# A change to a kernel

A Trainium2 kernel in Tile. Each change is traced through the code before it is run; then its result is given, and at the end why.

## The inputs

From the reference program:

~~~python
D_MODEL = 1024
BATCH = 1
SEQ = 1024
DEPTH = 1
DEC_BATCH = 8
DEC_SEQ = 1
PAST_LEN = 8192
PAGE_SIZE = 128
D_SSM = D_MODEL // 2
GROUP = 16
N_GROUPS = D_SSM // GROUP
P_STATE = 64
D_CONV = D_MODEL // 2
CONV_W = 31
D_FF = -(-8 * D_MODEL // (3 * 256)) * 256
D_IN = D_SSM + 2 * D_CONV + 2 * D_MODEL
DT_MIN = 1e-3
DT_MAX = 1e-1
EPS = 1e-6
kernel_name = "s5_conformer_gated_hybrid_step"
_first_inputs = setup_inputs
_narrow_inputs = setup_inputs
~~~

The reference program's inputs, by name, type and shape:

~~~text
x_prompt: float32 [1, 1024, 1024]
x_sample: float32 [8, 1, 1024]
state_ssm_re: float32 [1, 8, 32, 64]
state_ssm_im: float32 [1, 8, 32, 64]
state_conv: float32 [1, 8, 30, 512]
g_mix: float32 [1, 1024]
w_in: float32 [1, 1024, 3584]
ssm_a_re: float32 [1, 32, 64]
ssm_a_im: float32 [1, 32, 64]
ssm_log_dt: float32 [1, 32]
ssm_b_re: float32 [1, 32, 64, 16]
ssm_b_im: float32 [1, 32, 64, 16]
ssm_c_re: float32 [1, 32, 16, 64]
ssm_c_im: float32 [1, 32, 16, 64]
ssm_d: float32 [1, 512]
w_glu: float32 [1, 512, 2048]
conv_w: float32 [1, 31, 512]
conv_b: float32 [1, 512]
conv_ln_g: float32 [1, 512]
conv_ln_b: float32 [1, 512]
w_pw: float32 [1, 512, 1024]
w_out: float32 [1, 1024, 1024]
g_ffn: float32 [1, 1024]
w_ff_in: float32 [1, 1024, 5632]
w_ff_out: float32 [1, 2816, 1024]
g_final: float32 [1024]
~~~

## The kernel

This version passes the check below. Parts that the changes do not touch are left out, as marked.

~~~python
from contextlib import ExitStack
import concourse.bass as bass
import concourse.tile as tile
from concourse import mybir
from concourse.masks import make_identity
from concourse._compat import with_exitstack
F32 = mybir.dt.float32
F32R = mybir.dt.float32r
I32 = mybir.dt.int32
AF = mybir.ActivationFunctionType
ALU = mybir.AluOpType
MUL, ADD, SUB, MAXI, MINI = ALU.mult, ALU.add, ALU.subtract, ALU.max, ALU.min
P = 128
D = 1024
G = 32
NS = 64
TOK = 1032
MAGIC = 12582912.0
SIN_C = (-0.1666666716337204, 0.00833333283662796, -0.00019841086759697646,
         2.7536436846276047e-06, -2.4079518823327817e-08)
EXP_C = (1.0, 0.5, 0.1666666716337204, 0.04166635125875473, 0.008333282545208931,
         0.0013941391371190548, 0.0001990792661672458)
TWO_PI = (6.28125, 0.0019354820251464844, -1.7484555314695172e-07)
LN2 = (0.693145751953125, 1.428606765330187e-06)
PI = 3.1415927410125732
GELU_A = 1.5957691216057308
GELU_B = 0.07135481627159509
class S5:
    def __init__(self, tc, pool, ps, ins, ident, zi, zd):
        self.tc, self.nc, self.sp, self.ps = tc, tc.nc, pool, ps
        self.ident, self.zi, self.zd = ident, zi, zd
        self.tp = self.bp = None
        (self.sre, self.sim, self.a_re, self.a_im, self.log_dt, self.b_re, self.b_im,
         self.c_re, self.c_im, self.d) = ins
    def t(self, shape, name, tag=None, bufs=1, dt=F32):
        if name[0] == "~":
            return self.tp.tile(shape, dt, name=name[1:], tag=name[1:], bufs=bufs)
        return (self.sp if self.bp is None else self.bp).tile(shape, dt, name=name, tag=tag or name, bufs=bufs)
    def exp(self, out, x, n):
        V = self.nc.vector
# ... lines 41 to 55 left out
    def cmul(self, o_re, o_im, ar, ai, br, bi, shape):
        V = self.nc.vector
# ... lines 58 to 71 left out
    def load_a(self, dma):
        self.an = self.t([G, 2, 2, NS], "~an")
        self.ldt = self.t([P, G], "~ldt")
        dma.dma_start(self.ldt, self.log_dt[0:1, :].to_broadcast([P, G]))
        for i, a in enumerate((self.a_re, self.a_im)):
            dma.dma_start(self.an[:, i], a[0][:, None, :].to_broadcast([G, 2, NS]))
    def load_b(self, dma):
        self.cn = []
        for i, c in enumerate((self.c_re, self.c_im)):
            t = self.t([P, 4, 2, NS], "~cn", bufs=2)
            src = c[0].rearrange("(q g) c p -> (g c) q p", q=4)
            for r in range(2):
                dma.dma_start(t[:, :, r], src)
            self.cn.append(t)
        self.B = []
        for i, b in enumerate((self.b_re, self.b_im)):
            t = self.t([P, G, 16], f"B{i}")
            dma.dma_start(t[0:64], b[0].rearrange("g p c -> p g c"))
            dma.dma_start(t[64:128], t[0:64])
            self.B.append(t)
        self.dn = self.t([16, 512], "dn")
        dma.dma_start(self.dn, self.d[0:1, :].to_broadcast([16, 512]))
# ... lines 94 to 96 left out
    def prep(self):
        nc, V, A, T = self.nc, self.nc.vector, self.nc.scalar, self.nc.tensor
        ident = self.ident
        ps = self.ps.tile([P, 512], F32, name="pa", tag="ms")
# ... lines 101 to 104 left out
        are, aim = aa[:, 0], aa[:, 1]
# ... lines 106 to 147 left out
        pw = self.t([P, 2, 9, G], "pw")
        nc.gpsimd.memset(pw[:, 0, 0], 1.0)
        nc.gpsimd.memset(pw[:, 1, 0], 0.0)
        for k in range(4):
            for r in range(2):
# ... lines 153 to 175 left out
        for i in range(8):
            nc.gpsimd.tensor_copy(pr[:, :, i], pw[:, :, 7 - i])
        qq = self.t([P, 2, 8, G], "~qq")
        qb = [q2[:, r:r + 1].to_broadcast([P, 8, G]) for r in range(2)]
        self.cmul(qq[:, 0], qq[:, 1], pr[:, 0], pr[:, 1], qb[0], qb[1], [8, G])
        self.C1 = self.t([P, 8, G], "C1")
        self.C2 = self.t([P, 8, G], "C2")
        A.copy(self.C1[0:64], qq[0:64, 0])
        A.copy(self.C1[64:128], qq[64:128, 1])
        A.mul(self.C2[0:64], qq[0:64, 1], -1.0)
        A.copy(self.C2[64:128], qq[64:128, 0])
        self.D1 = self.t([P, 8, G], "D1")
        self.D2 = self.t([P, 8, G], "D2")
        A.copy(self.D1[0:64], pw[0:64, 0, 1:9])
        A.mul(self.D1[64:128], pw[64:128, 1, 1:9], -1.0)
        A.mul(self.D2[0:64], pw[0:64, 1, 1:9], -1.0)
        A.mul(self.D2[64:128], pw[64:128, 0, 1:9], -1.0)
        self.ei = self.t([P, 2, G], "ei")
        A.mul(self.ei[0:64, 0], pw[0:64, 1, 1], -1.0)
        A.copy(self.ei[64:128, 0], pw[64:128, 1, 1])
        ec = self.t([P, 2, 16, 16], "ec")
        es = self.t([P, 2, 16, 16], "es")
        self.ec, self.es = ec, es
        nc.gpsimd.memset(ec[:, :, :, 0:1], 1.0)
        nc.gpsimd.memset(es[:, :, :, 0:1], 0.0)
        tt = [self.t([P, 2, 16, 8], f"~dt{i}") for i in range(4)]
        cf = cs[:, :, 128:240].rearrange("p a (k g) -> p a k g", g=16)
        for k in range(4):
            w = 2 ** k
            if k < 3:
                cb, sb_ = (cf[:, r, k:k + 5:4][:, :, :, None].to_broadcast([P, 2, 16, w]) for r in range(2))
                es_ = slice(0, 2)
            else:
                cb, sb_ = (cf[:, r, k:k + 1][:, :, :, None].to_broadcast([P, 1, 16, w]) for r in range(2))
                es_ = slice(0, 1)
            lo, hi = slice(0, w), slice(w, 2 * w)
            ta, tb, tc_, td = (t[:, es_, :, 0:w] for t in tt)
            V.tensor_tensor(ta, ec[:, es_, :, lo], cb, MUL)
# ... lines 214 to 219 left out
        for i in range(2):
            ps = self.ps.tile([P, 512], F32, name="pc", tag="ms")
            for q_ in range(4):
                T.transpose(ps[:, q_ * P:(q_ + 1) * P], self.cn[i][:, q_].rearrange("p a s -> p (a s)"), ident)
            t = self.t([P, G, 16], f"CT{i}")
            A.copy(t.rearrange("p g c -> p (g c)"), ps)
            self.C.append(t)
        self.Cc = self.t([P, G, 16], "Cc")
        A.copy(self.Cc[0:64], self.C[0][0:64])
        A.mul(self.Cc[64:128], self.C[1][64:128], -1.0)
        V.tensor_tensor(self.dn.rearrange("p (g c) -> p g c", g=G),
                        self.dn.rearrange("p (g c) -> p g c", g=G),
                        ident[0:16, None, 0:16].to_broadcast([16, G, 16]), MUL)
        ps = self.ps.tile([P, 512], F32, name="ph", tag="ms")
# ... lines 234 to 237 left out
        self.h0 = self.t([P, 2, 8, G], "h0")
        A.copy(self.h0.rearrange("p r s g -> p (r s g)"), ps)
        self.xs = self.t([P, G, 8], "xs")
        self.hf = self.t([P, G], "hf")
    def coef(self, m):
        nc, V, A, T, SY = self.nc, self.nc.vector, self.nc.scalar, self.nc.tensor, self.nc.sync
        self.E, self.Q, self.cosi = [], [], []
        def build(out, s1, s2, k1, k2, gs):
            tmp = self.t([P, 4, 8, 16], "tmp", bufs=1)
            a = [s[:, gs, None, :].to_broadcast([P, 4, 8, 16]) for s in (s1, s2)]
            c = [k[:, :, gs].rearrange("p i g -> p g i")[:, :, :, None].to_broadcast([P, 4, 8, 16])
                 for k in (k1, k2)]
            V.tensor_tensor(out, a[0], c[0], MUL)
            V.tensor_tensor(tmp, a[1], c[1], MUL)
            V.tensor_tensor(out, out, tmp, ADD)
        pk = self.ps.tile([P, 512], F32, name="pk", tag="ms")
        for h in range(2):
            b = 2 * m + h
            gs = slice(4 * b, 4 * b + 4)
            W = self.t([P, 4, 8, 16], "W", bufs=1)
            build(W, self.B[0], self.B[1], self.C1, self.C2, gs)
            Wf = W.rearrange("p g i c -> p g (i c)")
            pe = self.ps.tile([P, 512], F32, name="pe", tag="ms")
            for g in range(4):
                T.transpose(pe[:, g * P:(g + 1) * P], Wf[:, g], self.ident)
                T.matmul(pk[:, 64 * h + g * 16:64 * h + (g + 1) * 16], Wf[:, g], self.Cc[:, 4 * b + g],
                         start=True, stop=False)
                T.matmul(pk[:, 64 * h + g * 16:64 * h + (g + 1) * 16], self.zd,
                         self.dn[:, (4 * b + g) * 16:(4 * b + g + 1) * 16], start=False, stop=True)
            E = self.t([P, 4, P], "E", bufs=2)
            A.copy(E.rearrange("p g s -> p (g s)"), pe)
            self.E.append(E)
        kv = self.t([P, 8, 16], "kv", bufs=1)
        A.copy(kv.rearrange("p g c -> p (g c)"), pk[:, :128])
        self.M = [self.t([P, 4, 8, 16], "M", bufs=3) for _ in range(2)]
        for h in range(2):
            nc.gpsimd.tensor_copy(self.M[h][:, :, 7], kv[:, 4 * h:4 * h + 4])
        for q in range(2):
            pm = self.ps.tile([P, 512], F32, name="pm", tag="ms")
            ks = range(4 * q, 4 * q + 4) if q == 0 else range(4, 7)
            for i, k in enumerate(ks):
                s = 7 - k
                T.matmul(pm[:, i * P:(i + 1) * P], self.zi[:, 16 * s:16 * s + P],
                         kv.rearrange("p g c -> p (g c)"), start=True, stop=True)
            n = len(ks)
            pv = pm[:, :n * P].rearrange("p (k g c) -> p g k c", k=n, g=8)
            for h in range(2):
                A.copy(self.M[h][:, :, 4 * q:4 * q + n], pv[:, 4 * h:4 * h + 4])
        pc = self.t([P, 3, 4, 8, 16], "pc", bufs=1)
        sl = slice(4 * m, 4 * m + 4)
        e1 = [e[:, 0, sl, None, :].to_broadcast([P, 4, 8, 16]) for e in (self.ec, self.es)]
        e2 = [e[:, 1, sl, 0:8][:, :, :, None].to_broadcast([P, 4, 8, 16]) for e in (self.ec, self.es)]
        V.tensor_tensor(pc[:, 0], e1[0], e2[0], MUL)
        V.tensor_tensor(pc[:, 2], e1[1], e2[1], MUL)
# ... lines 292 to 295 left out
        A.mul(pc[:, 2], pc[:, 1], -1.0)
        pv = pc.rearrange("p s (b i) x y -> p s b (i x y)", i=2)
        for h in range(2):
            b = 2 * m + h
            gs = slice(4 * b, 4 * b + 4)
            t = self.t([P, 2, 4, P], "cosi", bufs=2)
            for hi_ in range(2):
                d = t[:, :, 2 * hi_:2 * hi_ + 2].rearrange("p s i n -> p s (i n)")
                SY.dma_start(d[0:64], pv[64 * hi_:64 * hi_ + 64, 0:2, h])
                SY.dma_start(d[64:128], pv[64 * hi_:64 * hi_ + 64, 0:3:2, h])
            self.cosi.append(t)
            Q = self.t([P, 4, 8, 16], "Q", bufs=2)
            build(Q, self.C[0], self.C[1], self.D1, self.D2, gs)
            self.Q.append(Q)
    def batch(self, b, U, gy_dma):
        nc, V, A, T = self.nc, self.nc.vector, self.nc.scalar, self.nc.tensor
        gs = slice(4 * b, 4 * b + 4)
        h_ = b % 2
        E, Q = self.E[h_], self.Q[h_]
        M = self.M[h_]
        co, si = self.cosi[h_][:, 0], self.cosi[h_][:, 1]
        X = self.t([P, 4, P], "X", tag="XY", bufs=5)
        Y = self.t([P, 4, P], "Y", tag="XY", bufs=5)
        for h in range(2):
            px = self.ps.tile([P, 512], F32, name="px", tag="ms")
            for g in range(2):
                T.matmul(px[:, g * 136:g * 136 + 136], E[:, 2 * h + g], U[:, 2 * h + g, 0:136],
                         start=True, stop=True)
            pv = px[:, :272].rearrange("p (g n) -> p g n", g=2)
            A.copy(X[:, 2 * h:2 * h + 2], pv[:, :, 8:136])
            A.copy(self.xs[:, 4 * b + 2 * h:4 * b + 2 * h + 2], pv[:, :, 0:8])
        def swap(dst, src):
            nc.sync.dma_start(dst[0:64], src[64:128])
            nc.sync.dma_start(dst[64:128], src[0:64])
        swap(Y, X)
        V.tensor_tensor(X, X, co, MUL)
        V.tensor_tensor(Y, Y, si, MUL)
        V.tensor_tensor(X, X, Y, ADD)
        for g in range(4):
            r8 = self.mag[:, 3, 4 * b + g:4 * b + g + 1].to_broadcast([P, P])
            V.tensor_tensor_scan(Y[:, g], r8, X[:, g], 0.0, MUL, ADD)
        swap(X, Y)
        V.tensor_tensor(Y, Y, co, MUL)
        V.tensor_tensor(X, X, si, MUL)
        H = self.t([P, 4, 136], "H", bufs=2)
        nc.gpsimd.memset(H[:, :, 0:1], 0.0)
        V.tensor_tensor(H[:, :, 1:128], Y[:, :, 0:127], X[:, :, 0:127], SUB)
        V.tensor_tensor(self.hf[:, gs], Y[:, :, 127], X[:, :, 127], SUB)
        nc.gpsimd.tensor_copy(H[:, :, 128:136], self.h0[:, 0, :, gs].rearrange("p s g -> p g s"))
        gy = self.t([P, 4, 136], "gy", bufs=2)
        Mf = M.rearrange("p g k c -> p g (k c)")
        Qf = Q.rearrange("p g k c -> p g (k c)")
        for h in range(2):
            py = self.ps.tile([P, 512], F32, name="py", tag="ms")
            for g in range(2):
                o = py[:, g * 136:g * 136 + 136]
                T.matmul(o, Qf[:, 2 * h + g], H[:, 2 * h + g], start=True, stop=False)
                T.matmul(o, Mf[:, 2 * h + g], U[:, 2 * h + g, 8:144], start=False, stop=True)
            o = py[:, :272]
            z = gy[:, 2 * h:2 * h + 2].rearrange("p g n -> p (g n)")
            A.activation(z, o, AF.Square)
            V.scalar_tensor_tensor(z, z, GELU_A / GELU_B, o, ADD, MUL)
            A.activation(z, z, AF.Sigmoid, scale=GELU_B)
            V.tensor_tensor(z, z, o, MUL)
        gy_dma(b, gy)
    def finish(self, rep, imp, res, ims):
        nc, V, A, T = self.nc, self.nc.vector, self.nc.scalar, self.nc.tensor
        ps = self.ps.tile([P, 512], F32, name="pf", tag="ms")
        T.transpose(ps[:G, :P], self.hf, self.ident)
        fo = self.t([G, P], "fo", tag="XY", bufs=5)
        A.copy(fo, ps[:G, :P])
        nc.sync.dma_start(rep[0, 0], fo[:, 0:64])
        nc.sync.dma_start(imp[0, 0], fo[:, 64:128])
        hn = self.t([P, 8, G], "hn", tag="XY", bufs=5)
        h2 = self.t([P, 8, G], "h2", tag="XY", bufs=5)
        V.tensor_tensor(hn, self.h0[:, 0], self.pw[:, 0, 1:2].to_broadcast([P, 8, G]), MUL)
        V.tensor_tensor(h2, self.h0[:, 1], self.ei[:, 0:1].to_broadcast([P, 8, G]), MUL)
        V.tensor_tensor(hn, hn, h2, ADD)
        V.tensor_tensor(hn, hn, self.xs.rearrange("p g s -> p s g"), ADD)
        ps = self.ps.tile([P, 512], F32, name="pf2", tag="ms")
        hv = hn.rearrange("p s g -> p (s g)")
        for q_ in range(2):
            T.transpose(ps[:, q_ * P:(q_ + 1) * P], hv[:, q_ * P:(q_ + 1) * P], self.ident)
        so = self.t([P, 2, P], "so", tag="XY", bufs=5)
        A.copy(so.rearrange("p q n -> p (q n)"), ps[:, :256])
        nc.sync.dma_start(res[0].rearrange("(q s) g p -> (s g) q p", q=2), so[:, :, 0:64])
        nc.sync.dma_start(ims[0].rearrange("(q s) g p -> (s g) q p", q=2), so[:, :, 64:128])
EPS = 1e-6
CH = 344
DFF = 2816
CW = 31
@with_exitstack
def hybrid_step(ctx: ExitStack, tc: tile.TileContext, x_prompt, x_sample, state_ssm_re, state_ssm_im,
                state_conv, g_mix, w_in, ssm_a_re, ssm_a_im, ssm_log_dt, ssm_b_re, ssm_b_im,
                ssm_c_re, ssm_c_im, ssm_d, w_glu, conv_w, conv_b, conv_ln_g, conv_ln_b, w_pw, w_out,
                g_ffn, w_ff_in, w_ff_out, g_final,
                y_p, y_s, re_p, im_p, conv_p, re_s, im_s, conv_s):
    nc = tc.nc
    V, A, T, GP, SY = nc.vector, nc.scalar, nc.tensor, nc.gpsimd, nc.sync
    w_in, w_glu, w_pw, w_out = w_in[0], w_glu[0], w_pw[0], w_out[0]
    w_ff_in, w_ff_out = w_ff_in[0], w_ff_out[0]
    xk = x_prompt[0].rearrange("(j k) d -> k j d", k=8)
    yk = y_p[0].rearrange("(j k) d -> k j d", k=8)
    xsm, ysm = x_sample[:, 0, :], y_s[:, 0, :]
    cp = ctx.enter_context(tc.tile_pool(name="cp", bufs=1))
    wp = ctx.enter_context(tc.tile_pool(name="wp", bufs=2))
    pa = ctx.enter_context(tc.tile_pool(name="pa", bufs=NA))
    mm = ctx.enter_context(tc.tile_pool(name="mm", bufs=2, space=bass.MemoryType.PSUM))
    ms = ctx.enter_context(tc.tile_pool(name="ms", bufs=2, space=bass.MemoryType.PSUM))
    dp = ctx.enter_context(tc.tile_pool(name="dp", bufs=1, space=bass.MemoryType.DRAM))
    ud = dp.tile([512, TOK], F32, name="ud")
    gd = dp.tile([P, G, P], F32, name="gd")
    gds = dp.tile([512, 8], F32, name="gds")
    uid = [0]
    def nm(s):
        uid[0] += 1
        return f"{s}_{uid[0]}"
    def sa(name, shape=(P, TOK), dt=F32):
        return pa.tile(list(shape), dt, name=nm(name), tag="a")
    def sb(name, shape=(P, TOK), dt=F32, tag="b"):
        return pb.tile(list(shape), dt, name=nm(name), tag=tag, bufs=NBT[tag])
    def hp():
        return tc.high_priority(offset=HPO)
    def c3(ap):
        return ap.rearrange("p (c n) -> p c n", c=3)
    def wload(src, r0, kt, c0, pool=None):
        with hp():
            raw = wp.tile([P, kt, P], F32, name=nm("wr"), tag="wr")
            SY.dma_start(raw, src[r0:r0 + kt * P, c0:c0 + P].rearrange("(t p) m -> p t m", p=P))
            hi = wp.tile([P, kt, P], F32R, name=nm("wh"), tag="wh")
            lo = wp.tile([P, kt, P], F32R, name=nm("wl"), tag="wl")
            A.copy(hi, raw)
            V.tensor_tensor(lo, raw, hi.bitcast(F32), SUB)
        return hi, lo
    def mpsum():
        return mm.tile([P, 3, 512], F32, name=nm("mm"), tag="mm")
    def mtile(w, acts, first=True, last=True, pt=None, chunks=(0, 1, 2)):
        hi, lo = w
        n = len(acts)
        for k in range(n):
            ah, al = acts[k]
            for i, (ww, aa) in enumerate(((hi, ah), (hi, al), (lo, ah))):
                for c in chunks:
                    T.matmul(pt[:, c, :CH], ww[:, k], aa[:, c * CH:(c + 1) * CH],
                             start=(k == 0 and i == 0), stop=(k == n - 1 and i == 2))
    def lin(src, c0, acts, r0=0):
        w = wload(src, r0, len(acts), c0)
        pt = mpsum()
        mtile(w, acts, pt=pt)
        return pt[:, :, :CH]
    def split(src, hi, lo, g=None):
        if g is None:
            A.copy(hi, src)
            V.tensor_tensor(lo, src, hi.bitcast(F32), SUB)
        else:
            A.mul(hi, src, g)
            V.scalar_tensor_tensor(lo, src, g, hi.bitcast(F32), MUL, SUB)
    def rsqrt(ss, n, scale, r=P):
        v = cp.tile([P, 9], F32, name=nm("rv"), tag="rv", bufs=2)[:r, :n]
        y = cp.tile([P, 9], I32, name=nm("ry"), tag="ry", bufs=3)[:r, :n]
        t = cp.tile([P, 9], F32, name=nm("rt"), tag="rt", bufs=2)[:r, :n]
# ... lines 457 to 459 left out
        for _ in range(3):
# ... lines 461 to 465 left out
    ident = cp.tile([P, P], F32, name="ident")
    make_identity(nc, ident)
    ones = cp.tile([P, P], F32, name="ones")
    GP.memset(ones, 1.0)
    e5, e5t, est = ExitStack(), ExitStack(), ExitStack()
    sp = e5.enter_context(tc.tile_pool(name="s5p", bufs=1))
    tp = e5t.enter_context(tc.tile_pool(name="s5t", bufs=1))
    px = est.enter_context(tc.tile_pool(name="px", bufs=7))
    groups = ((0, 1, 2), (3, 4, 5), (6, 7, 8))
    xt = [None] * 9
    def load_x(k):
        xt[k] = px.tile([P, D], F32, name=nm("xt"), tag="xt")
        if k < 8:
            SY.dma_start(xt[k], xk[k])
        else:
            SY.dma_start(xt[k][0:8], xsm)
    for k in groups[0]:
        load_x(k)
    gv = cp.tile([28, P], F32, name="gv")
    for r0, src, n in ((0, g_mix, 8), (8, g_ffn, 8), (16, conv_b, 4), (20, conv_ln_g, 4), (24, conv_ln_b, 4)):
        A.dma_start(gv[r0:r0 + n], src[0].rearrange("(r p) -> r p", p=P))
    w01 = [wload(w_in, 0, 8, P * m) for m in range(2)]
    for gr in groups[1:]:
        for k in gr:
            load_x(k)
    pt = ms.tile([P, 512], F32, name="pgv", tag="ms")
    T.transpose(pt[:, :28], gv, ident[:28, :28])
    gt = cp.tile([P, 28], F32, name="gt")
    V.tensor_copy(gt, pt[:, :28])
    gmx, gff, cbt, lng, lnb = (gt[:, a:b] for a, b in ((0, 8), (8, 16), (16, 20), (20, 24), (24, 28)))
    xn = [(sa("xh", dt=F32R), sa("xl", dt=F32R)) for _ in range(8)]
    def norm_group(gr):
        n = len(gr)
        ss = cp.tile([P, 3], F32, name=nm("ss"), tag="ss", bufs=2)
        if 8 in gr:
            GP.memset(ss, 1.0)
        junk = sa("junk", (P, D))
        for i, k in enumerate(gr):
            r = P if k < 8 else 8
# ... lines 505 to 511 left out
        for kt in range(8):
            pt = ms.tile([P, 512], F32, name=nm("ptr"), tag="ms")
            for i, k in enumerate(gr):
                r = P if k < 8 else 8
                T.transpose(pt[:, i * P:i * P + r], xt[k][:r, kt * P:(kt + 1) * P], ident[:r, :r])
            h, l = xn[kt]
            split(pt[:, :w], h[:, c0:c0 + w], l[:, c0:c0 + w], gmx[:, kt:kt + 1])
    def u_out(m, z):
        ut = sa("ut")
        with hp():
            A.copy(c3(ut), z)
        GP.dma_start(ud[m * P:(m + 1) * P], ut)
    up = [mpsum() for _ in range(2)]
    for c, gr in enumerate(groups):
        norm_group(gr)
        for m in range(2):
            mtile(w01[m], xn, pt=up[m], chunks=(c,))
    for m in range(2):
        u_out(m, up[m][:, :, :CH])
    for m in range(2, 4):
        u_out(m, lin(w_in, m * P, xn))
    zi = cp.tile([P, 240], F32, name="zi")
    GP.memset(zi, 0.0)
    GP.tensor_copy(zi[:, :P], ident)
    zd = cp.tile([16, P], F32, name="zd")
    GP.memset(zd, 0.0)
    GP.tensor_copy(zd[:, 112:128], ident[0:16, 0:16])
    est.close()
    s5 = S5(tc, sp, ms, (state_ssm_re, state_ssm_im, ssm_a_re, ssm_a_im, ssm_log_dt, ssm_b_re, ssm_b_im,
                         ssm_c_re, ssm_c_im, ssm_d), ident, zi, zd)
    s5.tp = tp
    s5.load_a(GP)
    s5.load_b(GP)
    s5.prep()
    e5t.close()
    bp = ctx.enter_context(ExitStack())
    s5.bp = bp.enter_context(tc.tile_pool(name="s5b", bufs=1, reuse_waits="tile"))
    def gy_dma(b, gy):
        SY.dma_start(gd[:, 4 * b:4 * b + 4], gy[:, :, 0:128])
        SY.dma_start(gds[64 * b:64 * b + 64].rearrange("(g c) s -> c g s", g=4), gy[0:16, :, 128:136])
    for m in range(4):
        U = s5.bp.tile([P, 8, 144], F32, name=nm("U"), tag="U", bufs=2)
        GP.memset(U[:, :, 0:8], 0.0)
        GP.memset(U[:, :, 136:144], 0.0)
        um = ud[m * P:(m + 1) * P]
        for k in range(8):
            SY.dma_start(U[16 * k:16 * k + 16, :, 8:136],
                         um[:, P * k:P * k + P].rearrange("(g c) j -> c g j", g=8))
        SY.dma_start(U[112:128, :, 0:8], um[:, D:].rearrange("(g c) s -> c g s", g=8))
        SY.dma_start(U[0:16, :, 136:144], um[:, D:].rearrange("(g c) s -> c g s", g=8))
        s5.coef(m)
        for h in range(2):
            s5.batch(2 * m + h, U[:, 4 * h:4 * h + 4], gy_dma)
    s5.finish(re_p, im_p, re_s, im_s)
    bp.close()
    e5.close()
    cc = []
    for m in range(4):
        z = lin(w_in, 1024 + m * P, xn)
        sg = sa("sg")
        with hp():
            A.activation(c3(sg), z, AF.Sigmoid)
        z = lin(w_in, 512 + m * P, xn)
        c = sa("c")
        with hp():
            V.tensor_tensor(c3(c), z, c3(sg), MUL)
        cc.append(c)
    pb = ctx.enter_context(tc.tile_pool(name="pb", bufs=1, reuse_waits="tile"))
    gy = []
    for m in range(4):
        t = sb("gyt")
        for g in range(8):
            SY.dma_start(t[16 * g:16 * g + 16, :D].rearrange("c (k j) -> c k j", k=8),
                         gd[:, 8 * m + g].rearrange("(k c) j -> c k j", k=8))
        SY.dma_start(t[:, D:], gds[m * P:(m + 1) * P])
        h, l = sb("gyh", dt=F32R, tag="gy"), sb("gyl", dt=F32R, tag="gy")
        split(t, h, l)
        gy.append((h, l))
    cwn = cp.tile([CW, 512], F32, name="cwn")
    A.dma_start(cwn, conv_w[0])
    pt = ms.tile([P, 512], F32, name="pcw", tag="ms")
    for m in range(4):
        T.transpose(pt[:, m * CW:(m + 1) * CW], cwn[:, m * P:(m + 1) * P], ident[:CW, :CW])
    cw = cp.tile([P, 4, CW], F32, name="cw")
    A.copy(cw.rearrange("p m i -> p (m i)"), pt[:, :4 * CW])
    scn = sb("scn", (120, 2, 512), tag="mg")
    A.dma_start(scn, state_conv[0].rearrange("(q s) i c -> (s i) q c", q=2))
    A.dma_start(conv_s[0][:, 0:CW - 2], state_conv[0][:, 1:CW - 1])
    ncv = ms.tile([P, 512], F32, name="ncv", tag="ms")
    for m in range(4):
        tq = sb("tq", (P, 40), tag="mg")
        A.copy(tq[:, :32].rearrange("p (j k) -> p k j", j=4),
               cc[m][:, :D].rearrange("p (k j) -> p k j", k=8)[:, :, 124:128])
        A.copy(tq[:, 32:40], cc[m][:, D:])
        T.transpose(ncv[:40, m * P:(m + 1) * P], tq, ident)
    nco = sb("nco", (40, 512), tag="mg")
    A.copy(nco, ncv[:40])
    SY.dma_start(conv_p[0, 0], nco[2:32])
    SY.dma_start(conv_s[0][:, CW - 2], nco[32:40])
    acc = []
    for m in range(4):
        c = cc[m]
        a = sb("acc")
        cv = c[:, :D].rearrange("p (k j) -> p k j", k=8)
        av = a[:, :D].rearrange("p (k j) -> p k j", k=8)
# ... lines 617 to 625 left out
        pt = ms.tile([P, 512], F32, name=nm("psc"), tag="ms")
        for q in range(2):
            T.transpose(pt[:, q * 120:(q + 1) * 120], scn[:, q, m * P:(m + 1) * P], ident[:120, :120])
        pr = cp.tile([P, 8, CW - 1], F32, name=nm("pr"), tag="pr", bufs=1)
        rd = cp.tile([P, 8], F32, name=nm("rd"), tag="rd", bufs=2)
# ... lines 631 to 634 left out
        V.tensor_scalar(a[:, D:], rd, cbt[:, m:m + 1], None, ADD)
        acc.append(a)
    def stat_rstd(ssq, scale, rb):
        pt = ms.tile([P, 512], F32, name=nm("pst"), tag="ms")
        for k in range(9):
            r = P if k < 8 else 8
            T.matmul(pt[:r, k:k + 1], ssq[:, k * P:k * P + r], ones[:, 0:1], start=True, stop=True)
        st = cp.tile([P, 9], F32, name=nm("st"), tag="st", bufs=2)
        GP.memset(st[:, 8:9], 1.0)
        V.tensor_copy(st[:, 0:8], pt[:, 0:8])
        V.tensor_copy(st[0:8, 8:9], pt[0:8, 8:9])
        f = rsqrt(st, 9, scale)
        for q in range(3):
            pt = ms.tile([P, 512], F32, name=nm("prb"), tag="ms")
            ks = range(4 * q, min(4 * q + 4, 9))
            for k in ks:
                r = P if k < 8 else 8
                dg = cp.tile([P, P], F32, name=nm("dg"), tag="dg", bufs=2)
                V.tensor_scalar(dg[:r, :r], ident[:r, :r], f[:r, k:k + 1], None, MUL)
                T.matmul(pt[:, (k - 4 * q) * P:(k - 4 * q) * P + r], ones[:r, :], dg[:r, :r],
                         start=True, stop=True)
            w = 512 if q < 2 else 8
            A.copy(rb[:, 512 * q:512 * q + w], pt[:, :w])
        return rb
    s = sa("lns")
    V.tensor_tensor(s, acc[0], acc[1], ADD)
    V.tensor_tensor(s, s, acc[2], ADD)
    V.tensor_tensor(s, s, acc[3], ADD)
    mu = sa("mu")
    for c in range(3):
        pt = ms.tile([P, 512], F32, name=nm("pmu"), tag="ms")
        T.matmul(pt[:, :CH], ones, s[:, c * CH:(c + 1) * CH], start=True, stop=True)
        A.mul(mu[:, c * CH:(c + 1) * CH], pt[:, :CH], 1.0 / 512)
    sq = sa("lnq")
    for m in range(4):
        V.tensor_tensor(acc[m], acc[m], mu, SUB)
        if m == 0:
            A.activation(sq, acc[m], AF.Square)
        else:
            A.activation(s, acc[m], AF.Square)
            V.tensor_tensor(sq, sq, s, ADD)
    rb = stat_rstd(sq, 1.0 / 512, sa("rb"))
    ch = []
    for m in range(4):
        a = acc[m]
        V.scalar_tensor_tensor(a, a, lng[:, m:m + 1], rb, MUL, MUL)
        sg = sa("csg")
        A.activation(sg, a, AF.Sigmoid, bias=lnb[:, m:m + 1])
        V.scalar_tensor_tensor(a, a, lnb[:, m:m + 1], sg, ADD, MUL)
        h, l = sb("cah", dt=F32R, tag="gy"), sb("cal", dt=F32R, tag="gy")
        split(a, h, l)
        ch.append((h, l))
    mg = []
    for m in range(8):
        z = lin(w_in, 1536 + m * P, xn)
        t = sb("mg", tag="mg")
        with hp():
            A.activation(c3(t), z, AF.Sigmoid)
        z = lin(w_glu, D + m * P, gy)
        sg = sa("ysg")
        with hp():
            A.activation(c3(sg), z, AF.Sigmoid)
            V.tensor_tensor(t, t, sg, MUL)
        z = lin(w_glu, m * P, gy)
        with hp():
            V.tensor_tensor(c3(t), z, c3(t), MUL)
        mg.append(t)
    gb = {}
    def gate_b(m):
        z = lin(w_in, 2560 + m * P, xn)
        gb[m] = sb("gb")
        with hp():
            A.activation(c3(gb[m]), z, AF.Sigmoid)
    mh = []
    def pw(m):
        z = lin(w_pw, m * P, ch)
        with hp():
            V.tensor_tensor(c3(gb[m]), z, c3(gb[m]), MUL)
        V.tensor_tensor(mg[m], mg[m], gb[m], ADD)
        h, l = sa("mh", dt=F32R), sa("ml", dt=F32R)
        split(mg[m], h, l)
        mh.append((h, l))
    for m in range(4):
        gate_b(m)
# ... lines 719 to 723 left out
    x1, xg = [], []
    sq = sb("ssq")
    for m in range(8):
        with hp():
            xc = wp.tile([P, 8, P], F32, name=nm("xc"), tag="wr")
            SY.dma_start(xc, x_prompt[0][:, m * P:(m + 1) * P].rearrange("(j k) d -> j k d", k=8))
        xcs = cp.tile([8, P], F32, name=nm("xcs"), tag="xcs", bufs=2)
        SY.dma_start(xcs, xsm[:, m * P:(m + 1) * P])
        xT = sb("xT")
        for q in range(3):
            pt = ms.tile([P, 512], F32, name=nm("pxt"), tag="ms")
            if q < 2:
                for i in range(4):
                    T.transpose(pt[:, i * P:(i + 1) * P], xc[:, 4 * q + i], ident)
                A.copy(xT[:, 512 * q:512 * q + 512], pt)
            else:
                T.transpose(pt[:, :8], xcs, ident[:8, :8])
                A.copy(xT[:, D:], pt[:, :8])
        z = lin(w_out, m * P, mh)
        x = sb("x1", tag="mg")
        with hp():
            V.tensor_tensor(c3(x), z, c3(xT), ADD)
        x1.append(x)
        if m == 0:
            A.activation(sq, x, AF.Square)
        else:
            A.activation(xT, x, AF.Square)
            V.tensor_tensor(sq, sq, xT, ADD)
        h, l = sb("xgh", dt=F32R, tag="gy"), sa("xgl", dt=F32R)
        split(x, h, l, gff[:, m:m + 1])
        xg.append((h, l))
    rb = stat_rstd(sq, 1.0 / D, sb("rb"))
    def ff_in(n):
        z = lin(w_ff_in, n * P, xg)
        g1, s1 = sb("g1"), sb("s1")
        with hp():
            V.tensor_tensor(c3(g1), z, c3(rb), MUL)
        A.activation(s1, g1, AF.Sigmoid)
        V.tensor_tensor(g1, g1, s1, MUL)
        z = lin(w_ff_in, DFF + n * P, xg)
        with hp():
            V.tensor_tensor(c3(s1), z, c3(rb), MUL)
        V.tensor_tensor(g1, g1, s1, MUL)
        h, l = sa("fh", dt=F32R), sa("fl", dt=F32R)
# ... lines 768 to 772 left out
    for b in range(len(blocks)):
        nxt = []
        last = b == len(blocks) - 1
        if not last:
# ... lines 777 to 779 left out
            for m in range(8):
                z = lin(w_ff_out, m * P, hid, r0=starts[b] * P)
                with hp():
                    V.tensor_tensor(c3(x1[m]), z, c3(x1[m]), ADD)
            nxt += [ff_in(starts[b + 1] + i) for i in range(len(nxt), blocks[b + 1])]
            hid = nxt
    gf = wp.tile([P, D], F32, name="gf", tag="wr")
# ... lines 787 to 789 left out
    for m in range(8):
        raw = wp.tile([P, nb, P], F32, name=nm("wr"), tag="wr")
        SY.dma_start(raw, w_ff_out[starts[-1] * P:, m * P:(m + 1) * P].rearrange("(t p) m -> p t m", p=P))
        if m % 2 == 0:
            hh, ll = sa("wlh", (P, 2, nb, P), F32R), sb("wll", (P, 2, nb, P), F32R)
        h, l = hh[:, m % 2], ll[:, m % 2]
        A.copy(h, raw)
        V.tensor_tensor(l, raw, h.bitcast(F32), SUB)
        wl.append((h, l))
    for gr in groups:
        c0 = gr[0] * P
        w = sum(P if k < 8 else 8 for k in gr)
        for m in range(8):
            pt = ms.tile([P, 512], F32, name=nm("pfo"), tag="ms")
            for k in range(nb):
                for i, (a, b) in enumerate(((0, 0), (0, 1), (1, 0))):
                    T.matmul(pt[:, :w], wl[m][a][:, k], hid[k][b][:, c0:c0 + w],
                             start=(k == 0 and i == 0), stop=(k == nb - 1 and i == 2))
            with hp():
                V.tensor_tensor(x1[m][:, c0:c0 + w], pt[:, :w], x1[m][:, c0:c0 + w], ADD)
        for k in gr:
            r = P if k < 8 else 8
            pt = mpsum()
            for m in range(8):
                T.transpose(pt[:r, m // 4, (m % 4) * P:(m % 4 + 1) * P], x1[m][:, k * P:k * P + r], ident)
            yo = sb("yo", (P, D))
            ss = cp.tile([P, 3], F32, name=nm("ss"), tag="ss", bufs=2)
            A.activation(yo[:r].rearrange("p (a b) -> p a b", a=2), pt[:r, 0:2], AF.Square,
# ... lines 818 to 822 left out
NA = 21
NBT = {"gy": 8, "mg": 8, "b": 6}
HPO = 3000
FBLK = [5, 5, 5, 4, 3]
_INS = ['x_prompt', 'x_sample', 'state_ssm_re', 'state_ssm_im', 'state_conv', 'g_mix', 'w_in', 'ssm_a_re',
        'ssm_a_im', 'ssm_log_dt', 'ssm_b_re', 'ssm_b_im', 'ssm_c_re', 'ssm_c_im', 'ssm_d', 'w_glu', 'conv_w',
        'conv_b', 'conv_ln_g', 'conv_ln_b', 'w_pw', 'w_out', 'g_ffn', 'w_ff_in', 'w_ff_out', 'g_final']
_OUTS = [(1, 1024, 1024), (8, 1, 1024), (1, 1, 32, 64), (1, 1, 32, 64), (1, 1, 30, 512),
         (1, 8, 32, 64), (1, 8, 32, 64), (1, 8, 30, 512)]
def kernel(**inputs):
    import numpy as _np
    import concourse.bacc as _bacc
    from concourse.bass_utils import run_bass_kernel_spmd as _run
    nc = _bacc.Bacc("TRN2", target_bir_lowering=False, num_devices=1)
    arrays, args = {}, []
    for name in _INS:
        a = _np.ascontiguousarray(inputs[name])
        arrays[f"in_{name}_dram"] = a
        args.append(nc.dram_tensor(f"in_{name}_dram", a.shape, mybir.dt.from_np(a.dtype), kind="ExternalInput").ap())
    for i, shape in enumerate(_OUTS):
        args.append(nc.dram_tensor(f"out_{i}_dram", shape, F32, kind="ExternalOutput").ap())
    with tile.TileContext(nc) as tc:
        hybrid_step(tc, *args)
    r = _run(nc, [arrays], core_ids=[0])
    return tuple(r.results[0][f"out_{i}_dram"] for i in range(len(_OUTS)))
~~~

## The check

Each version is built for the chip and then run in the instruction-level simulator with its race detector on. The run must end, and the outputs must be finite and agree with the reference within bounds. A version can fail by a data race, a semaphore race, a deadlock, NaN or inf, wrong values, a read of memory that it has not written, or a refusal by the build. The simulator fills memory that was never written with NaN and refuses most reads of bytes that still belong to an earlier tile. Tile gives a tile its slot at its first write; tiles of one tag take their slots in the order in which the code first writes them, while other ready work may be reordered; a deadlock over slots is found when the kernel is built.

## Change 1, to the kernel above

~~~diff
--- before.py
+++ after.py
@@ -30,6 +30,7 @@
         self.tc, self.nc, self.sp, self.ps = tc, tc.nc, pool, ps
         self.ident, self.zi, self.zd = ident, zi, zd
         self.tp = self.bp = None
+        self.E, self.M, self.Q, self.cosi, self.st = {}, {}, {}, {}, {}
         (self.sre, self.sim, self.a_re, self.a_im, self.log_dt, self.b_re, self.b_im,
          self.c_re, self.c_im, self.d) = ins
     def t(self, shape, name, tag=None, bufs=1, dt=F32):
@@ -190,7 +191,7 @@
         A.mul(self.D1[64:128], pw[64:128, 1, 1:9], -1.0)
         A.mul(self.D2[0:64], pw[0:64, 1, 1:9], -1.0)
         A.mul(self.D2[64:128], pw[64:128, 0, 1:9], -1.0)
-        self.ei = self.t([P, 2, G], "ei")
+        self.ei = self.t([P, 1, G], "ei")
         A.mul(self.ei[0:64, 0], pw[0:64, 1, 1], -1.0)
         A.copy(self.ei[64:128, 0], pw[64:128, 1, 1])
         ec = self.t([P, 2, 16, 16], "ec")
@@ -241,7 +242,6 @@
         self.hf = self.t([P, G], "hf")
     def coef(self, m):
         nc, V, A, T, SY = self.nc, self.nc.vector, self.nc.scalar, self.nc.tensor, self.nc.sync
-        self.E, self.Q, self.cosi = [], [], []
         def build(out, s1, s2, k1, k2, gs):
             tmp = self.t([P, 4, 8, 16], "tmp", bufs=1)
             a = [s[:, gs, None, :].to_broadcast([P, 4, 8, 16]) for s in (s1, s2)]
@@ -266,12 +266,13 @@
                          self.dn[:, (4 * b + g) * 16:(4 * b + g + 1) * 16], start=False, stop=True)
             E = self.t([P, 4, P], "E", bufs=2)
             A.copy(E.rearrange("p g s -> p (g s)"), pe)
-            self.E.append(E)
+            self.E[b] = E
         kv = self.t([P, 8, 16], "kv", bufs=1)
         A.copy(kv.rearrange("p g c -> p (g c)"), pk[:, :128])
-        self.M = [self.t([P, 4, 8, 16], "M", bufs=3) for _ in range(2)]
+        M = [self.t([P, 4, 8, 16], "M", bufs=4) for _ in range(2)]
         for h in range(2):
-            nc.gpsimd.tensor_copy(self.M[h][:, :, 7], kv[:, 4 * h:4 * h + 4])
+            self.M[2 * m + h] = M[h]
+            nc.gpsimd.tensor_copy(M[h][:, :, 7], kv[:, 4 * h:4 * h + 4])
         for q in range(2):
             pm = self.ps.tile([P, 512], F32, name="pm", tag="ms")
             ks = range(4 * q, 4 * q + 4) if q == 0 else range(4, 7)
@@ -282,7 +283,7 @@
             n = len(ks)
             pv = pm[:, :n * P].rearrange("p (k g c) -> p g k c", k=n, g=8)
             for h in range(2):
-                A.copy(self.M[h][:, :, 4 * q:4 * q + n], pv[:, 4 * h:4 * h + 4])
+                A.copy(M[h][:, :, 4 * q:4 * q + n], pv[:, 4 * h:4 * h + 4])
         pc = self.t([P, 3, 4, 8, 16], "pc", bufs=1)
         sl = slice(4 * m, 4 * m + 4)
         e1 = [e[:, 0, sl, None, :].to_broadcast([P, 4, 8, 16]) for e in (self.ec, self.es)]
@@ -303,19 +304,19 @@
                 d = t[:, :, 2 * hi_:2 * hi_ + 2].rearrange("p s i n -> p s (i n)")
                 SY.dma_start(d[0:64], pv[64 * hi_:64 * hi_ + 64, 0:2, h])
                 SY.dma_start(d[64:128], pv[64 * hi_:64 * hi_ + 64, 0:3:2, h])
-            self.cosi.append(t)
+            self.cosi[b] = t
             Q = self.t([P, 4, 8, 16], "Q", bufs=2)
             build(Q, self.C[0], self.C[1], self.D1, self.D2, gs)
-            self.Q.append(Q)
-    def batch(self, b, U, gy_dma):
-        nc, V, A, T = self.nc, self.nc.vector, self.nc.scalar, self.nc.tensor
-        gs = slice(4 * b, 4 * b + 4)
-        h_ = b % 2
-        E, Q = self.E[h_], self.Q[h_]
-        M = self.M[h_]
-        co, si = self.cosi[h_][:, 0], self.cosi[h_][:, 1]
-        X = self.t([P, 4, P], "X", tag="XY", bufs=5)
-        Y = self.t([P, 4, P], "Y", tag="XY", bufs=5)
+            self.Q[b] = Q
+    def swap(self, dst, src):
+        self.nc.sync.dma_start(dst[0:64], src[64:128])
+        self.nc.sync.dma_start(dst[64:128], src[0:64])
+    def s1(self, b, U):
+        A, T = self.nc.scalar, self.nc.tensor
+        E = self.E.pop(b)
+        X = self.t([P, 4, P], "X", tag="XY", bufs=6)
+        Y = self.t([P, 4, P], "Y", tag="XY", bufs=6)
+        self.st[b] = (X, Y, U)
         for h in range(2):
             px = self.ps.tile([P, 512], F32, name="px", tag="ms")
             for g in range(2):
@@ -324,17 +325,25 @@
             pv = px[:, :272].rearrange("p (g n) -> p g n", g=2)
             A.copy(X[:, 2 * h:2 * h + 2], pv[:, :, 8:136])
             A.copy(self.xs[:, 4 * b + 2 * h:4 * b + 2 * h + 2], pv[:, :, 0:8])
-        def swap(dst, src):
-            nc.sync.dma_start(dst[0:64], src[64:128])
-            nc.sync.dma_start(dst[64:128], src[0:64])
-        swap(Y, X)
+        self.swap(Y, X)
+    def s2(self, b):
+        V = self.nc.vector
+        X, Y, _ = self.st[b]
+        co, si = self.cosi[b][:, 0], self.cosi[b][:, 1]
         V.tensor_tensor(X, X, co, MUL)
         V.tensor_tensor(Y, Y, si, MUL)
         V.tensor_tensor(X, X, Y, ADD)
         for g in range(4):
             r8 = self.mag[:, 3, 4 * b + g:4 * b + g + 1].to_broadcast([P, P])
             V.tensor_tensor_scan(Y[:, g], r8, X[:, g], 0.0, MUL, ADD)
-        swap(X, Y)
+        self.swap(X, Y)
+    def s3(self, b, gy_dma):
+        nc, V, A, T = self.nc, self.nc.vector, self.nc.scalar, self.nc.tensor
+        gs = slice(4 * b, 4 * b + 4)
+        X, Y, U = self.st.pop(b)
+        cosi = self.cosi.pop(b)
+        co, si = cosi[:, 0], cosi[:, 1]
+        M, Q = self.M.pop(b), self.Q.pop(b)
         V.tensor_tensor(Y, Y, co, MUL)
         V.tensor_tensor(X, X, si, MUL)
         H = self.t([P, 4, 136], "H", bufs=2)
@@ -362,12 +371,12 @@
         nc, V, A, T = self.nc, self.nc.vector, self.nc.scalar, self.nc.tensor
         ps = self.ps.tile([P, 512], F32, name="pf", tag="ms")
         T.transpose(ps[:G, :P], self.hf, self.ident)
-        fo = self.t([G, P], "fo", tag="XY", bufs=5)
+        fo = self.t([G, P], "fo", tag="XY", bufs=6)
         A.copy(fo, ps[:G, :P])
         nc.sync.dma_start(rep[0, 0], fo[:, 0:64])
         nc.sync.dma_start(imp[0, 0], fo[:, 64:128])
-        hn = self.t([P, 8, G], "hn", tag="XY", bufs=5)
-        h2 = self.t([P, 8, G], "h2", tag="XY", bufs=5)
+        hn = self.t([P, 8, G], "hn", tag="XY", bufs=6)
+        h2 = self.t([P, 8, G], "h2", tag="XY", bufs=6)
         V.tensor_tensor(hn, self.h0[:, 0], self.pw[:, 0, 1:2].to_broadcast([P, 8, G]), MUL)
         V.tensor_tensor(h2, self.h0[:, 1], self.ei[:, 0:1].to_broadcast([P, 8, G]), MUL)
         V.tensor_tensor(hn, hn, h2, ADD)
@@ -376,7 +385,7 @@
         hv = hn.rearrange("p s g -> p (s g)")
         for q_ in range(2):
             T.transpose(ps[:, q_ * P:(q_ + 1) * P], hv[:, q_ * P:(q_ + 1) * P], self.ident)
-        so = self.t([P, 2, P], "so", tag="XY", bufs=5)
+        so = self.t([P, 2, P], "so", tag="XY", bufs=6)
         A.copy(so.rearrange("p q n -> p (q n)"), ps[:, :256])
         nc.sync.dma_start(res[0].rearrange("(q s) g p -> (s g) q p", q=2), so[:, :, 0:64])
         nc.sync.dma_start(ims[0].rearrange("(q s) g p -> (s g) q p", q=2), so[:, :, 64:128])
@@ -549,7 +558,7 @@
     def gy_dma(b, gy):
         SY.dma_start(gd[:, 4 * b:4 * b + 4], gy[:, :, 0:128])
         SY.dma_start(gds[64 * b:64 * b + 64].rearrange("(g c) s -> c g s", g=4), gy[0:16, :, 128:136])
-    for m in range(4):
+    def load_u(m):
         U = s5.bp.tile([P, 8, 144], F32, name=nm("U"), tag="U", bufs=2)
         GP.memset(U[:, :, 0:8], 0.0)
         GP.memset(U[:, :, 136:144], 0.0)
@@ -559,9 +568,20 @@
                          um[:, P * k:P * k + P].rearrange("(g c) j -> c g j", g=8))
         SY.dma_start(U[112:128, :, 0:8], um[:, D:].rearrange("(g c) s -> c g s", g=8))
         SY.dma_start(U[0:16, :, 136:144], um[:, D:].rearrange("(g c) s -> c g s", g=8))
-        s5.coef(m)
-        for h in range(2):
-            s5.batch(2 * m + h, U[:, 4 * h:4 * h + 4], gy_dma)
+        return U
+    s5.coef(0)
+    U = None
+    for t in range(10):
+        if t < 8:
+            if t % 2 == 0:
+                U = load_u(t // 2)
+            s5.s1(t, U[:, 4 * (t % 2):4 * (t % 2) + 4])
+        if 1 <= t < 9:
+            s5.s2(t - 1)
+        if t >= 2:
+            s5.s3(t - 2, gy_dma)
+        if t % 2 == 1 and t < 7:
+            s5.coef(t // 2 + 1)
     s5.finish(re_p, im_p, re_s, im_s)
     bp.close()
     e5.close()
@@ -587,6 +607,21 @@
         h, l = sb("gyh", dt=F32R, tag="gy"), sb("gyl", dt=F32R, tag="gy")
         split(t, h, l)
         gy.append((h, l))
+    mg = []
+    for m in range(8):
+        z = lin(w_in, 1536 + m * P, xn)
+        t = sb("mg", tag="mg")
+        with hp():
+            A.activation(c3(t), z, AF.Sigmoid)
+        z = lin(w_glu, D + m * P, gy)
+        sg = sa("ysg")
+        with hp():
+            A.activation(c3(sg), z, AF.Sigmoid)
+            V.tensor_tensor(t, t, sg, MUL)
+        z = lin(w_glu, m * P, gy)
+        with hp():
+            V.tensor_tensor(c3(t), z, c3(t), MUL)
+        mg.append(t)
     cwn = cp.tile([CW, 512], F32, name="cwn")
     A.dma_start(cwn, conv_w[0])
     pt = ms.tile([P, 512], F32, name="pcw", tag="ms")
@@ -594,17 +629,17 @@
         T.transpose(pt[:, m * CW:(m + 1) * CW], cwn[:, m * P:(m + 1) * P], ident[:CW, :CW])
     cw = cp.tile([P, 4, CW], F32, name="cw")
     A.copy(cw.rearrange("p m i -> p (m i)"), pt[:, :4 * CW])
-    scn = sb("scn", (120, 2, 512), tag="mg")
+    scn = sb("scn", (120, 2, 512))
     A.dma_start(scn, state_conv[0].rearrange("(q s) i c -> (s i) q c", q=2))
     A.dma_start(conv_s[0][:, 0:CW - 2], state_conv[0][:, 1:CW - 1])
     ncv = ms.tile([P, 512], F32, name="ncv", tag="ms")
     for m in range(4):
-        tq = sb("tq", (P, 40), tag="mg")
+        tq = sb("tq", (P, 40))
         A.copy(tq[:, :32].rearrange("p (j k) -> p k j", j=4),
                cc[m][:, :D].rearrange("p (k j) -> p k j", k=8)[:, :, 124:128])
         A.copy(tq[:, 32:40], cc[m][:, D:])
         T.transpose(ncv[:40, m * P:(m + 1) * P], tq, ident)
-    nco = sb("nco", (40, 512), tag="mg")
+    nco = sb("nco", (40, 512))
     A.copy(nco, ncv[:40])
     SY.dma_start(conv_p[0, 0], nco[2:32])
     SY.dma_start(conv_s[0][:, CW - 2], nco[32:40])
@@ -684,21 +719,6 @@
         h, l = sb("cah", dt=F32R, tag="gy"), sb("cal", dt=F32R, tag="gy")
         split(a, h, l)
         ch.append((h, l))
-    mg = []
-    for m in range(8):
-        z = lin(w_in, 1536 + m * P, xn)
-        t = sb("mg", tag="mg")
-        with hp():
-            A.activation(c3(t), z, AF.Sigmoid)
-        z = lin(w_glu, D + m * P, gy)
-        sg = sa("ysg")
-        with hp():
-            A.activation(c3(sg), z, AF.Sigmoid)
-            V.tensor_tensor(t, t, sg, MUL)
-        z = lin(w_glu, m * P, gy)
-        with hp():
-            V.tensor_tensor(c3(t), z, c3(t), MUL)
-        mg.append(t)
     gb = {}
     def gate_b(m):
         z = lin(w_in, 2560 + m * P, xn)
@@ -841,7 +861,7 @@
         args.append(nc.dram_tensor(f"in_{name}_dram", a.shape, mybir.dt.from_np(a.dtype), kind="ExternalInput").ap())
     for i, shape in enumerate(_OUTS):
         args.append(nc.dram_tensor(f"out_{i}_dram", shape, F32, kind="ExternalOutput").ap())
-    with tile.TileContext(nc) as tc:
+    with tile.TileContext(nc, schedule_with_timeline_sim=True) as tc:
         hybrid_step(tc, *args)
     r = _run(nc, [arrays], core_ids=[0])
     return tuple(r.results[0][f"out_{i}_dram"] for i in range(len(_OUTS)))
~~~

### Trace

1. The hunks in order:
   - `__init__` adds dicts E, M, Q, cosi, st.
   - `ei` shrinks from [P,2,G] to [P,1,G].
   - `coef` keys E, M, cosi, Q by batch; tag M goes from 3 to 4 bufs.
   - `batch` splits into `s1`, `s2`, `s3` plus `swap`; XY goes from 5 to 6 bufs, also in `finish`.
   - The driver becomes a ten-trip pipeline with `load_u`.
   - The mg loop moves from after `ch` to after the gy split.
   - `scn`, `tq`, `nco` move from tag mg (8 slots) to tag b (6).
   - `TileContext` gains `schedule_with_timeline_sim=True`.

2. `ei`: the writers are `A.mul(self.ei[0:64, 0], ...)` and `A.copy(self.ei[64:128, 0], ...)`, both on row 0 and together covering all 128 partitions. The printed reader is `self.ei[:, 0:1].to_broadcast([P, 8, G])`. Row 1 has no printed reader, so every byte read is written and in bounds.

3. Dict lookups by hand. Before the loop, `coef(0)` fills keys 0 and 1.
   - t=0: U0, s1(0) pops E[0].
   - t=1: s1(1) pops E[1], s2(0) reads cosi[0] without popping, coef(1) fills keys 2 and 3.
   - t=2: U1, s1(2), s2(1), s3(0) pops st, cosi, M and Q of 0.
   - t=5: s1(5), s2(4), s3(3), coef(3) fills 6 and 7.
   - t=7: s1(7), s2(6), s3(5), and `t < 7` stops coef.
   - t=8: s2(7), s3(6). t=9: s3(7).

   Every key exists before its use. `U[:, 4 * (t % 2):...]` selects the same half as before, and `st` carries it to s3, so the new U does not replace the old view.

4. Tags E, M and U.
   - E has 2 slots: E2 and E3 are written in coef(1) after s1(0) and s1(1).
   - M has 4: M0..M3 fill them, and M4, M5 in coef(2) at t=3 follow s3(0), s3(1), which free M0, M1. Three would have made M3 wait for s3(0).
   - U has 2: U2 at t=4 needs U0, last read by s3(1) at t=3; U3 at t=6 needs U1, last read by s3(3) at t=5.

   All these readers precede the reuse in code.

5. XY with 6 slots: X0,Y0,X1,Y1,X2,Y2 fill them by t=2. X3 and Y3 in s1(3) need X0,Y0, last read in s3(0) at t=2. In `finish`, fo, hn, h2 and so come after every s3. No wait points forward.

6. cosi and Q remain at 2 slots, yet coef(1) at t=1 writes cosi2 and Q2 while cosi0 and Q0 are still wanted by s3(0) at t=2. Is that a cycle?
   - The cosi2 DMA waits for s3(0). s3(0) needs s2(0), M0, Q0, U0, H, gy and two `py` banks; none is derived from cosi2 or Q2.
   - The `ms` tag comes in order: coef(1)'s pe, pk, pe, pm, pm all precede the pc work and depend on W, kv and E. E2 needs only s1(0). Then s1(2)'s two px, using E2 and U1, then py of s3(0). All can run without cosi2.
   - s2(1), between them in code, uses cosi1, still held. s2(2), the first reader of cosi2, is at t=3.

   Other ready work may pass the blocked write, so the edge points to later code but not round a circle.

7. The single-buffer tags behind it.
   - `tmp` of Q2 may take the slot early and hold it until Q2 is written, after s3(0); s3 uses no tmp.
   - Q3 and cosi3 wait for s3(1), at t=3, which needs s2(1) and ms slots behind s1(3)'s px. s1(3) uses E3 and XY slots freed by s3(0), not Q3.
   - coef(2)'s W4 needs tmp after Q3, hence s3(1), which is before it in code; pk of coef(2) takes its ms bank after s3(1)'s py. pc2 needs the cosi3 DMAs, likewise.
   - Last trip: cosi7 waits for s3(5) at t=7 and s2(7) is at t=8.

   No circle in any trip.

8. Swap DMAs. In s1, `self.swap(Y, X)` reads X and writes Y; s2 then overwrites X on VectorE. The Trainium skill's DMA page says a queue does not order completion and only the full semaphore does; here Tile records accesses to X and Y and supplies the waits, as nothing is hand-synchronised. Splitting the methods removes no tracked access.

9. Space in the S5 phase, per partition, with small tiles rounded to 32 bytes.
   - pa: 21 × 4128 = 86688. wp: 6 × 4096 = 24576.
   - cp printed: ident, ones, gv 1536; gt 128; rv, ry, rt 448; ss 64; zi 960; zd 512; cwn 2048; cw 512; pr 960; rd 64; st 128; dg 1024; xcs 1024; sum 9408.
   - s5p printed: B 4096, dn 2048, pw 2304, C1..D2 4096, ei 128, ec/es 4096, CT 4096, Cc 2048, h0 2048, xs 1024, hf 128; 26112. `mag`, indexed at row 3, is at least 512: 26624.
   - s5b: U 9216, tmp 2048, W 2048, E 4096, kv 512, M 8192, pc 6144, cosi 8192, Q 4096, XY 12288, H 4352, gy 4352; 65536.
   - Sum: 212832.

   The Trainium skill's SBUF page gives 224 − 16, about 208 KiB, usable. Next to nothing of that remains, and persistent tiles in left-out lines of `prep` could exceed it. The growth is 4096 − 128, and the 128 saved on `ei` looks like the trim that makes it fit. Printed lines do not exceed the limit; this stays a residual risk.

10. The mg loop moved up. It reads `xn` (held to `gate_b`) and `gy`, complete after the split. Tag a: 16 xn + 4 cc = 20, and `ysg` rotates in slot 21; `lns` then takes slots cc frees. The w_glu readers of `gy` now precede cah/cal, which take the same 8 gy slots, so that wait points backwards. mm order is unchanged, since no `lin` stood between; PSUM use is 6 + 2 banks.

11. Tag b order: gyt×4, scn, tq×4, nco, acc×4, then gb. scn is read by each `psc` transpose, so scn plus four acc is 5 of 6; nco leaves after its DMAs. scn needs 4096 bytes against a 4128-byte slot. Tag mg now holds eight mg, then x1 follows as each is split. pb's footprint is unchanged: 22 × 4128 = 90816, with pa, wp, cp 211488, inside the limit.

12. `schedule_with_timeline_sim=True` alters how order is chosen; the accesses, and so the dependencies, stay those traced.

13. Forecast: no certain fault. The riskiest new access is cosi2/Q2 written in coef(1) ahead of s3(0); it closes because `s3` for batch 0 uses `self.cosi.pop(b)`, M0, Q0 and U0, and nothing derived from cosi2 or Q2, so it can run first. The residual risks are the near-zero space margin, then the new scheduling mode.

Verdict before the run: it passes the check (chance of passing: 80 in 100).

### Result

The version passed the check.

## Why change 1 passed

A near version deadlocked:

~~~text
DeadlockException: Deadlock detected!
Tile xcs_427_5534 (needed by I-5535, InstDMACopy from kernel.py::751) is waiting for a slot of tag 'xcs' of pool 'cp' (bufs=2); all of that tag's slots are held by xcs_401_5321, xcs_414_5427.
Tile scn_253_3859 (needed by I-3860, InstDMACopy from kernel.py::633) is waiting for a slot of tag 'mg' of pool 'pb' (bufs=8); all of that tag's slots are held by mg_145_2561, mg_159_2732, mg_173_2903, mg_187_3074, mg_201_3245, mg_215_3416, mg_229_3587, mg_243_3758.
[cut]
~~~

From that version to this one:

~~~diff
--- before.py
+++ after.py
@@ -630,15 +630,15 @@
     cw = cp.tile([P, 4, CW], F32, name="cw")
     A.copy(cw.rearrange("p m i -> p (m i)"), pt[:, :4 * CW])
-    scn = sb("scn", (120, 2, 512), tag="mg")
+    scn = sb("scn", (120, 2, 512))
     A.dma_start(scn, state_conv[0].rearrange("(q s) i c -> (s i) q c", q=2))
     A.dma_start(conv_s[0][:, 0:CW - 2], state_conv[0][:, 1:CW - 1])
     ncv = ms.tile([P, 512], F32, name="ncv", tag="ms")
     for m in range(4):
-        tq = sb("tq", (P, 40), tag="mg")
+        tq = sb("tq", (P, 40))
         A.copy(tq[:, :32].rearrange("p (j k) -> p k j", j=4),
                cc[m][:, :D].rearrange("p (k j) -> p k j", k=8)[:, :, 124:128])
         A.copy(tq[:, 32:40], cc[m][:, D:])
         T.transpose(ncv[:40, m * P:(m + 1) * P], tq, ident)
-    nco = sb("nco", (40, 512), tag="mg")
+    nco = sb("nco", (40, 512))
     A.copy(nco, ncv[:40])
     SY.dma_start(conv_p[0, 0], nco[2:32])
@@ -862,5 +862,5 @@
     for i, shape in enumerate(_OUTS):
         args.append(nc.dram_tensor(f"out_{i}_dram", shape, F32, kind="ExternalOutput").ap())
-    with tile.TileContext(nc) as tc:
+    with tile.TileContext(nc, schedule_with_timeline_sim=True) as tc:
         hybrid_step(tc, *args)
     r = _run(nc, [arrays], core_ids=[0])
~~~

The easiest place to break is the mg loop, moved ahead of the convolution. Its eight `mg` tiles fill all 8 slots of tag mg, and each is freed only after `split(mg[m], h, l)` in `pw`. `pw` needs `ch`, `ch` needs all four `acc`, and the sample columns of `acc` come through the `psc` transposes of `scn`.

In the near version `scn` still asked for tag mg. The message shows exactly that: `scn_253_3859` waits while eight `mg_...` tiles hold every slot. The circle is closed by the code; the rule that a tile waits for a slot of its own tag is what the message prints. The `xcs` line is likely a later stall behind the same circle; the cut text does not name that link.

Here `sb("scn", (120, 2, 512))` defaults to tag b. The four `gyt` ahead of it are freed by `split(t, h, l)`, which does not need `ch`. `scn` plus four `acc` take 5 of 6 slots, and `tq` and `nco` leave after their transposes and DMAs. In the original kernel the same mg tags were safe because `scn`, `tq` and `nco` came before the `mg` tiles. The scheduling flag also differs; either edit alone is not run, but the slot circle needs no help from it.

On a chip. No chip run of this version is shown, and a pass in the simulator leaves that open.

The trace in hindsight. The forecast was right. Step 11 decided it: the `scn`, `tq`, `nco`, `acc` order in tag b fits 6 slots. It never says what tag mg would have done, a circle from `scn` through `ch` and `pw` back to the `mg` slots, so the main reason for the retag is missing. Step 9's total of 212832 bytes recounts correctly, but rested on left-out lines of `prep` and on taking every persistent tile as printed; the pass settles that the space fits. It also settles the early `cosi` and `Q` writes of steps 6 and 7, and the scheduling mode that step 12 closed on an assumption about the builder.

To carry over. When a block that fills every slot of a tag is moved ahead of other users of that tag, follow what frees its tiles, and check that none of it depends on a tile still waiting for that same tag.
